# A change to a kernel

A Trainium2 kernel in raw Bass. Each change is traced through the code before it is run; then its result is given, and at the end why.

## The inputs

From the reference program:

~~~python
D_MODEL = 4096
BATCH = 1
SEQ = 256
DEPTH = 1
D_MIX = D_MODEL
MLSTM_WIDTH = D_MIX // 2
MLSTM_HEADS = 4
MLSTM_V_DIM = MLSTM_WIDTH // MLSTM_HEADS
MLSTM_QK_DIM = MLSTM_V_DIM // 2
MLSTM_QK_WIDTH = MLSTM_HEADS * MLSTM_QK_DIM
MLSTM_CHUNK = 64
CONV_WIDTH = 4
NSA_WIDTH = D_MIX - MLSTM_WIDTH
NSA_HEAD_DIM = 128
NSA_HEADS = NSA_WIDTH // NSA_HEAD_DIM
NSA_KV_GROUPS = 4
NSA_HPG = NSA_HEADS // NSA_KV_GROUPS
NSA_KV_WIDTH = NSA_KV_GROUPS * NSA_HEAD_DIM
CMP_BLOCK = 32
CMP_STRIDE = 16
SLC_BLOCK = 64
SLC_TOP_N = 16
WINDOW = 512
QUERY_BLOCK = 64
FORCE_BONUS = 1000.0
REL_BUCKETS = 32
REL_MAX_EXACT = REL_BUCKETS // 2
REL_MAX_DISTANCE = 1024
RMS_EPS = 1e-6
NEG_LOGIT = -1e30
SPLIT_SIZES = (
    MLSTM_QK_WIDTH, MLSTM_QK_WIDTH, MLSTM_WIDTH, MLSTM_WIDTH, MLSTM_WIDTH,
    MLSTM_HEADS, MLSTM_HEADS,
    NSA_WIDTH,
    NSA_KV_WIDTH, NSA_KV_WIDTH,
    NSA_KV_WIDTH, NSA_KV_WIDTH,
    NSA_KV_WIDTH, NSA_KV_WIDTH,
    3 * NSA_HEADS,
    NSA_WIDTH,
)
def setup_inputs(seed: int = 0) -> dict:
    key = jax.random.key(seed)
    ks = jax.random.split(key, 16)
    nrm = jax.random.normal
    f32 = jnp.float32
    return {
        "x": nrm(ks[0], (BATCH, SEQ, D_MODEL), f32),
        "norm_gain": 1.0 + 0.02 * nrm(ks[1], (D_MODEL,), f32),
        "w_in": nrm(ks[2], (D_MODEL, IN_COLS), f32) * D_MODEL ** -0.5,
        "w_conv": nrm(ks[3], (CONV_WIDTH, 2 * MLSTM_QK_WIDTH), f32) * CONV_WIDTH ** -0.5,
        "b_igate": 0.1 * nrm(ks[4], (MLSTM_HEADS,), f32),
        "b_fgate": 3.0 + 0.5 * nrm(ks[5], (MLSTM_HEADS,), f32),
        "mlstm_norm_gain": 1.0 + 0.02 * nrm(ks[6], (MLSTM_WIDTH,), f32),
        "cmp_k_pos": 0.1 * nrm(ks[7], (CMP_BLOCK, NSA_HEAD_DIM), f32),
        "cmp_k_w1": nrm(ks[8], (CMP_BLOCK, NSA_HEAD_DIM, NSA_HEAD_DIM), f32) * (CMP_BLOCK * NSA_HEAD_DIM) ** -0.5,
        "cmp_k_w2": nrm(ks[9], (NSA_HEAD_DIM, NSA_HEAD_DIM), f32) * NSA_HEAD_DIM ** -0.5,
        "cmp_v_pos": 0.1 * nrm(ks[10], (CMP_BLOCK, NSA_HEAD_DIM), f32),
        "cmp_v_w1": nrm(ks[11], (CMP_BLOCK, NSA_HEAD_DIM, NSA_HEAD_DIM), f32) * (CMP_BLOCK * NSA_HEAD_DIM) ** -0.5,
        "cmp_v_w2": nrm(ks[12], (NSA_HEAD_DIM, NSA_HEAD_DIM), f32) * NSA_HEAD_DIM ** -0.5,
        "rel_bias": 0.5 * nrm(ks[13], (REL_BUCKETS, NSA_HEADS), f32),
        "w_out": nrm(ks[14], (D_MIX, D_MODEL), f32) * D_MIX ** -0.5,
        "final_norm_gain": 1.0 + 0.02 * nrm(ks[15], (D_MODEL,), f32),
    }
def setup_inputs(seed=0):
    import zlib
    import numpy as np
    out = dict(_drawn_inputs(seed))
    spreads = {}
    factors = {'norm_gain': 3.787,
     'b_igate': 8.0,
     'mlstm_norm_gain': 7.184,
     'cmp_k_pos': 8.0,
     'cmp_k_w1': 2.716,
     'cmp_k_w2': 2.771,
     'cmp_v_pos': 5.289,
     'final_norm_gain': 2.826}
    for name, (base, spread) in spreads.items():
        noise = np.random.default_rng([zlib.crc32(name.encode()), seed]).standard_normal(out[name].shape)
        drawn = base * np.exp(spread * noise) if base else spread * noise
        out[name] = jnp.asarray(drawn.astype(out[name].dtype))
    for name, factor in factors.items():
        out[name] = (out[name] * factor).astype(out[name].dtype)
    return out
~~~

## The kernel

This version passes the check below. Parts that the changes do not touch are left out, as marked.

~~~python
import math
from contextlib import ExitStack
import numpy as np
import concourse.bass as bass
from concourse import mybir
F32 = mybir.dt.float32
F32R = mybir.dt.float32r
ALU = mybir.AluOpType
ACT = mybir.ActivationFunctionType
AX = mybir.AxisListType.X
P = 128
T = 256
TT = T // P
D = 4096
KT_IN = D // P
BW = 512
PAIRS = KT_IN // 2
RING = 4
LOADED = 32
LOOKAHEAD = 3
# ... lines 21 to 37 left out
SMALL_PAIRS, CMP_PAIRS = 4, 4
EXTRA = SMALL_PAIRS + 2 * CMP_PAIRS
SMALL_K = KT_IN // SMALL_PAIRS
CMP_PL = CMP_S // CMP_PAIRS
MIXED = 2
def mixed_block():
    steps, extras = [], list(range(EXTRA))
    for c in range(PAIRS):
        if c % 2 == 1 or c >= 2 * SMALL_PAIRS:
            steps.append((extras.pop(0), None))
        steps.append((None, c))
    assert not extras
    return [(MIXED * PAIRS + j, *step) for j, step in enumerate(steps)]
UNIT0, UNIT_STEP, UNITS = 3, 3, HPG * TT
TOE = 383
NP16 = 16
CHUNKS = T // CMP_S
CIN = GROUPS * T + CMP_L
# ... lines 56 to 62 stand in the diff
class Count:
    def __init__(self):
        self.base, self.n, self.i, self.per = 0, 0, None, 0
    def enter(self, i, per):
        self.base, self.n, self.i, self.per = self.base + self.n, 0, i, per
    def leave(self, turns):
        assert self.n == self.per, (self.n, self.per)
        self.base, self.n, self.i = self.base + self.per * turns, 0, None
    def value(self):
        v = self.base + self.n
# ... lines 73 to 79 stand in the diff
        def sb(name, cols, dt=F32, parts=P):
            return ctx.enter_context(nc.sbuf_tensor(name, [parts, cols], dt))
        def sem(name):
            return ctx.enter_context(nc.semaphore(name))
# ... lines 84 to 94 stand in the diff
        KIB = 1024
        arena_start = (nc.sbuf_base + 31) // 32 * 32
        sb("arena", (32 * KIB + 55552) // 4)
        def at(name, kib, cols, dt=F32, parts=P):
            return nc.alloc_sbuf_tensor_at(name, [parts, cols], dt,
                                           offset=arena_start + int(kib * KIB))
        wide = at("wide", 0, TT * D)
        x_nat = wide[:, :].rearrange("p (a d) -> p a d", a=TT)
        mix_a = wide[:, 0:D].rearrange("p (a c) -> p a c", a=TT)
        mix_m = wide[:, D:2 * D].rearrange("p (a c) -> p a c", a=TT)
        res = x_nat
        cin = [[at(f"cmp_{kind}_{part}", (2 * i + j) * 5.5, CIN, F32R)[:, :]
                for j, part in enumerate(("hi", "lo"))] for i, kind in enumerate("kv")]
        def by_group(m):
            return m[:, 0:GROUPS * T].rearrange("p (g t) -> p g t", t=T)
        k_hi, k_lo = [at(n, 16 + 8 * i, 2 * GROUPS * T, F32R)[:, :].rearrange(
            "p (j g t) -> p j g t", j=2, g=GROUPS) for i, n in enumerate(("k_hi", "k_lo"))]
        Z = 32
# ... lines 113 to 143 left out
        sw_hi, sw_lo = [at(n, Z + 51.25 + 1.5 * i, 384, F32R) for i, n in enumerate(("sw_hi", "sw_lo"))]
        gain_f = at("gain_f", Z + 16, D)
        xres = at("xres", Z + 32, 2 * TT * BW)[:, :].rearrange("p (n a c) -> p n a c", n=2, a=TT)
        junk = at("junk", Z + 36, 1024)
        warm = at("warm", Z + 46, BW, F32R)
        hid_n = at("hid_n", Z + 43, 2 * 2 * P, parts=ROWS)
        hid = at("hid", Z + 40, 2 * 64)
        hid_e = at("hid_e", Z + 40.5, 2 * 64)
        a_row = at("a_row", Z + 41, T, parts=4)
        m_row = at("m_row", Z + 42, T, parts=4)
        c128 = sb("c128", consts.shape[1])
        const = {}
        o = 0
        for name, n in CONST_COLS:
            const[name] = c128[:, o:o + n]
            o += n
        ident, tri, diag_mask = const["ident"], const["tri"], const["diag_mask"]
        cmp_01 = const["cmp_01"].rearrange("p (a n) -> p a n", a=TT)
# ... lines 162 to 168 stand in the diff
        ss = sb("ss", TT)
        rstd = sb("rstd", TT)
        m_half = sb("m_half", TT)
        eps_m = sb("eps_m", TT)
        inv_m = sb("inv_m", TT)
        def by_head(name, n=HEADS_M):
            return sb(name, TT * n)[:, :].rearrange("p (a n) -> p a n", a=TT)
        small = by_head("small", N_SMALL)
        g_sig = by_head("g_sig", N_GATE)
        f_abs, log_f, f_cum = by_head("f_abs"), by_head("log_f"), by_head("f_cum")
        a_col, e_neg_m = by_head("a_col"), by_head("e_neg_m")
        m_neg = sb("m_neg", TT * HEADS_M)[:, :].rearrange("p (h a) -> p h a", a=TT)
        hid_b = sb("hid_b", 2)
        kc_split = sb("kc_split", 2 * GROUPS * NP16, F32R)[:, :].rearrange("p (s c) -> p s c", s=2)
        kc_hi, kc_lo = kc_split[:, 0], kc_split[:, 1]
        nmax = sb("nmax", 3)
        rsum = sb("rsum", 3)
        coef = sb("coef", 3)
        den = sb("den", TT)
        ssm = sb("ssm", TT)
        hr = sb("hr", TT)
        ssf = by_head("ssf", N_OUT)
        fr = sb("fr", TT)
        spare = sb("spare", 3)
        acc = [[bank("acc_a0"), bank("acc_a1")], [bank("acc_b0"), bank("acc_b1")]]
        bx, by, bz, bv = bank("bank_x"), bank("bank_y"), bank("bank_z"), bank("bank_v")
        def halves(t):
# ... lines 196 to 202 stand in the diff
        warm_set = sem("warm_set")
        consts_in = sem("consts_in")
        w_loaded = [sem(f"w_loaded{i}") for i in range(RING)]
        hi_done = sem("hi_done")
        lo_done = sem("lo_done")
        pe_used = sem("pe_used")
        acc0_full = sem("acc0_full")
        acc0_free = sem("acc0_free")
        acc1_free = sem("acc1_free")
        act_chain = sem("act_chain")
        dve_chain = sem("dve_chain")
        pool_chain = sem("pool_chain")
        pre_pe, pre_dve, pre_act, pre_pool = [sem(f"pre_{e}") for e in ("pe", "dve", "act", "pool")]
        ht_ready = sem("ht_ready")
        ht_hi = sem("ht_hi")
        ht_lo = sem("ht_lo")
        toe_in = sem("toe_in")
        tr_done = sem("tr_done")
# ... lines 221 to 278 left out
        XC = 512
        T_CK, T_CV, T_SK, T_WK, T_AQ, T_MQK = 0, 1, 2, 3, 4, 8
        def piece_map(*entries):
            found = {}
            for slot, piece in entries:
                found.setdefault(slot, []).append(piece)
            return found
        @block.sync
        def _(sp):
            def slot_of(s, k=0, n=2):
                return w_raw[:, (2 * s + k) * BW:(2 * s + k + n) * BW]
            def fetch(q, s, cols=2 * BW):
                if not isinstance(q, int) or q >= RING:
                    sp.wait_ge(lo_done, q - RING + 1)
                sp.dma_start(slot_of(s)[:, 0:cols], w_all[bass.ds(q * P, P), 0:cols]
                             ).then_inc(w_loaded[s], LOADED)
            def fetch_x(i):
                sp.dma_start(x_nat[:, :, i * XC:(i + 1) * XC],
# ... lines 297 to 305 stand in the diff
            fetch_xt(0)
            sp.dma_start(slot_of(0, 0, 1), w_all[0:P, 0:BW]).then_inc(half_in, 16)
            sp.dma_start(slot_of(0, 1, 1), w_all[0:P, BW:2 * BW]
                         ).then_inc(w_loaded[0], LOADED)
# ... lines 310 to 323 stand in the diff
            for q in range(PAIRS, 2 * PAIRS):
                fetch(q, q % RING)
            for q, i, _ in mixed_block():
                fetch(q, q % RING, SMALL_K * N_SMALL if i is not None and i < SMALL_PAIRS else 2 * BW)
            with sp.Fori(MIXED + 1, B_OUT + N_OUT) as b:
                for c in range(PAIRS):
                    fetch(b * PAIRS + (c + EXTRA), c % RING)
            y_dram = out[0].rearrange("(a p) d -> p a d", p=P)
            for t, done in enumerate((y0_done, y1_done)):
                for i in range(4):
                    cols = slice(i * Y_COLS, (i + 1) * Y_COLS)
                    sp.wait_ge(done, i + 1)
                    if (t, i) == (0, 3):
                        sp.wait_ge(y0_last, 1)
                    sp.dma_start(y_dram[:, t, cols], res[:, t, cols]).then_inc(stored, 16)
            sp.wait_ge(stored, 2 * 4 * 16)
        @block.tensor
        def _(pe):
# ... lines 342 to 349 left out
            def wide(parity, t, kk, s, k):
                cols = slice((2 * s + k) * BW, (2 * s + k + 1) * BW)
                toks = slice(t * P, (t + 1) * P)
                return passes(acc[parity][t][:, :], (lhs_hi[:, kk, toks], lhs_lo[:, kk, toks]),
                              (w_hi[:, cols], w_lo[:, cols]), kk == 0, kk == KT_IN - 1)
            def pair(b, c, parity, free=None):
                s = c % RING
                pe.wait_ge(lo_done, b * PAIRS + (c + extra + 1))
# ... lines 358 to 364 left out
                last.then_inc(pe_used, 1)
            def stream(b, parity, pieces=None):
                free = None
                if not isinstance(b, int) or b >= 2:
                    free = ((acc0_free, b - 1), (acc1_free, b - 1))
                for c in range(PAIRS):
                    for piece in (pieces or {}).get(c, ()):
                        piece()
                    pair(b, c, parity, free)
            def transpose_stage(event, b):
                pe.wait_ge(acc0_free, b + 1)
                pe.wait_ge(acc1_free, b + 1)
                if not isinstance(event, int) or event > 0:
                    pe.wait_ge(tr_lo, event)
                for cc in range(4):
                    for t in range(TT):
                        o = (cc % 2) * T + t * P
                        last = pe.transpose((bv, bx)[cc // 2][:, o:o + P],
                                            stage[:, t, cc * P:(cc + 1) * P], ident)
                last.then_inc(tr_done, 1)
# ... lines 385 to 414 stand in the diff
            stream(1, 1, {6: [lambda: transpose_stage(T_CK, 0)]})
            def small_pair(q, i):
                for t in range(TT):
                    for k in range(SMALL_K):
                        kk = i * SMALL_K + k
                        col = (q % RING) * 2 * BW + k * N_SMALL
                        toks = slice(t * P, (t + 1) * P)
                        yield two_products((by, bz)[t][:, :], N_SMALL,
                                           (lhs_hi[:, kk, toks], lhs_lo[:, kk, toks]),
                                           w_split[:, :, col:col + N_SMALL],
                                           kk == 0, kk == KT_IN - 1)
            def compressor_pair(q, j, i):
                for m in range(CMP_PL):
                    at_ = i * CMP_PL + m
                    cols = slice((q % RING) * 2 * BW, (q % RING + 1) * 2 * BW)
                    yield passes((bx, bv)[j][0:ROWS, 0:2 * P].rearrange("p (h e) -> p h e", h=2),
                                 [part[:, at_:at_ + (ROWS - 1) * CMP_S + 1:CMP_S]
                                  for part in cin[j]],
                                 [w[:, cols].rearrange("p (h c) -> p h c", h=2)[
                                     :, :, m * P:(m + 1) * P] for w in (w_hi, w_lo)],
                                 at_ == 0, at_ == CMP_S - 1)
            def narrow_products(q, i):
# ... lines 437 to 439 left out
                pe.wait_ge(lo_done, q + 1)
# ... lines 441 to 443 left out
            for n, (q, i, c) in enumerate(steps):
# ... lines 445 to 455 left out
                pe.wait_ge(lo_done, q + 1)
                for t in range(TT):
                    if c == 0:
                        pe.wait_ge((acc0_free, acc1_free)[t], MIXED - 1)
                    for k in range(2):
                        for _ in range(share):
                            last = next(narrow)
                        if closes and (t, k) == (TT - 1, 1):
                            last.then_inc(pe_used, 1)
# ... lines 465 to 467 left out
                last.then_inc(pe_used, 1)
# ... lines 469 to 605 left out
            def mix_t(c):
# ... lines 607 to 614 left out
                if c >= 2:
                    pe.wait_ge(ht_lo, PAIRS + c - 1)
# ... lines 617 to 625 left out
            for c in range(PAIRS):
                if MIX_LATE <= c < MIX_LATE + PAIRS - MIX_EARLY:
                    mix_t(MIX_EARLY + c - MIX_LATE)
                pe.wait_ge(ht_lo, PAIRS + c + 1)
# ... lines 630 to 640 left out
            for t in range(TT):
                for c in range(PAIRS - RING, PAIRS):
                    if t == 0:
                        pe.wait_ge(lo_done, (N_OUT - 1 + B_OUT) * PAIRS + (c + extra + 1))
                    for k in range(2):
                        last = wide(1, t, 2 * c + k, c % RING, k)
                    if t == 1:
                        last.then_inc(pe_used, 1)
# ... lines 649 to 651 left out
        def _(act):
# ... lines 653 to 658 left out
            def split(q, s, turn):
                if not isinstance(q, int) or q >= RING:
                    act.wait_ge(pe_used, q - RING + 1)
                act.wait_ge(w_loaded[s], turn)
                cols = slice(s * 2 * BW, (s + 1) * 2 * BW)
                act.activation(w_hi[:, cols], w_raw[:, cols], ACT.Copy).then_inc(hi_done, 1)
            def slot(b, c):
                n = c + LOOKAHEAD + extra
                split(b * PAIRS + n, n % RING,
                      b * (PAIRS // RING * LOADED) + LOADED * (n // RING + 1))
            def take(b, parity, dst):
                act.wait_ge(acc0_full, b + 1)
                act.activation(dst, acc[parity][0][:, :], ACT.Copy,
                               scale=rstd[:, 0:1]).then_inc(acc0_free, 1)
            def stream(b, pieces=None, first=False):
                for c in range(PAIRS):
                    if not first:
                        slot(b, c)
                    for piece in (pieces or {}).get(c, ()):
                        piece()
                    if first:
                        slot(b, c)
            def tiles(t):
                return t.rearrange("p (g t) -> p g t", t=T)
            def transposed(event, dst):
                act.wait_ge(tr_done, event + 1)
                act.activation(dst(0), tiles(bv[:, :]), ACT.Copy)
                act.activation(dst(1), tiles(bx[:, :]), ACT.Copy).then_inc(tr_hi, 1)
            def staged_values(b, dst):
# ... lines 688 to 695 stand in the diff
                        act.wait_ge(xt_in[i], 16)
                for kk in (2 * c, 2 * c + 1):
                    last = act.activation(lhs_hi[:, kk, :], x_t[:, kk, :], ACT.Copy,
                                          scale=gain_t[:, kk:kk + 1])
                last.then_inc(ht_hi, 1)
            def mix_hi(c):
                act.wait_ge(ht_ready, c + 1)
                act.wait_ge(pe_used, (B_OUT - 1) * PAIRS + (EXTRA + 1) + c)
                for k in range(2):
                    kk = 2 * c + k
# ... lines 706 to 713 stand in the diff
            act.activation(w_hi[:, BW:2 * BW], w_raw[:, BW:2 * BW], ACT.Copy).then_inc(hi_done, 1)
            first_hi(1)
            split(1, 1, LOADED)
            first_hi(2)
            split(2, 2, LOADED)
            for c in range(PAIRS):
                if c + 3 < PAIRS:
                    first_hi(c + 3)
                slot(0, c)
                if c >= PAIRS - 8:
                    i, t = divmod(c - (PAIRS - 8), 2)
                    act.wait_ge(x_in[2 * i], 16)
                    act.wait_ge(x_in[2 * i + 1], 16)
# ... lines 727 to 733 stand in the diff
            def positions_hi():
                act.activation(cin[0][0][:, GROUPS * T:], pos_t[:, 0:CMP_L], ACT.Copy)
                act.activation(cin[1][0][:, GROUPS * T:], pos_t[:, CMP_L:2 * CMP_L], ACT.Copy
                               ).then_inc(pre_act, 1)
            stream(1, {7: [lambda: transposed(T_CK, lambda i: by_group(cin[0][0])[:, 2 * i:2 * i + 2, :])],
                       10: [positions_hi]})
            act.wait_ge(tr_done, T_CK + 1)
            take(1, 1, stage[:, 0, :])
            def small_exponentials():
                act.wait_ge(pre_dve, 4)
                act.activation(g_sig[:, :, :], small[:, :, N_IF:], ACT.Exp, scale=-1.0
                               ).then_inc(pre_act, 1)
                link(act.activation(log_f[:, :, :], f_abs[:, :, :], ACT.Exp, scale=-1.0))
                act.activation(log_f[:, :, :], log_f[:, :, :], ACT.Ln, bias=1.0
                               ).then_inc(pre_act, 1)
            def hidden_exponentials():
                act.wait_ge(pre_dve, 5)
                act.activation(hid_e[:, :], hid[:, :], ACT.Exp, scale=-1.0).then_inc(pre_act, 1)
            def compressed_hi():
                act.wait_ge(pre_pe, 2)
                act.activation(kc_hi[:, :], by[:, 0:GROUPS * NP16], ACT.Copy)
                act.activation(vc_hi[0:N_CMP, :], bz[0:N_CMP, :], ACT.Copy).then_inc(pre_act, 1)
            def e_neg_m_exp():
                act.wait_ge(pre_dve, 10)
                act.activation(e_neg_m[:, :, :], e_neg_m[:, :, :], ACT.Exp, scale=-1.0
                               ).then_inc(pre_act, 1)
            for j, (q, _, _) in enumerate(mixed_block()):
                q += LOOKAHEAD
# ... lines 762 to 781 left out
            def group_pieces(g, last):
# ... lines 783 to 791 left out
                def weights_hi(u):
                    n = P * (u % TT + 1)
                    act.wait_ge(pt_ready, g * UNITS + u + 1)
                    act.activation(halves(pt_hi)[:, :, 0:n], halves(bz)[:, :, 0:n], ACT.Copy)
                    act.activation(pct_hi[0:N_CMP, :], bv[0:N_CMP, 2 * P:3 * P],
                                   ACT.Copy).then_inc(pt_hi_done, 1)
# ... lines 798 to 828 left out
            def head_pieces(h):
                b = 4 * h + B_MLSTM
                def conv_inputs():
                    act.wait_ge(tr_done, h + (T_MQK + 1))
                    act.activation(conv_in[:, 0:2, 3:PADT], tiles(bv[:, :]),
                                   ACT.Copy).then_inc(tr_hi, 1)
# ... lines 835 to 846 left out
                def qk_hi_part():
                    act.wait_ge(qk_done, h + 1)
                    act.activation(qk_hi[:, :, :], qk[:, :, :], ACT.Copy).then_inc(qk_hi_done, 1)
                def sw_hi_part():
                    act.wait_ge(sw_done, h + 1)
                    act.activation(sw_hi[:, :], sw[:, :], ACT.Copy).then_inc(sw_hi_done, 1)
# ... lines 853 to 900 left out
            for c in range(PAIRS):
# ... lines 902 to 906 left out
                if c == 9:
# ... lines 908 to 910 left out
                    act.dma_start(gain_f[:, :], final_norm_gain.rearrange("(o n) -> o n", o=1)
                                  .broadcast_to([P, D])).then_inc(gf_in, 16)
            def out_block(n, i, last=False):
                for c in range(PAIRS - LOOKAHEAD if last else PAIRS):
# ... lines 915 to 929 left out
            for i in range(4):
                cols = slice(i * Y_COLS, min((i + 1) * Y_COLS, LAST))
                act.activation(res[:, 0, cols], res[:, 0, cols], ACT.Copy,
# ... lines 933 to 936 left out
        def _(dve):
# ... lines 938 to 943 left out
            def lo(q, s):
                dve.wait_ge(hi_done, q + 1)
                cols = slice(s * 2 * BW, (s + 1) * 2 * BW)
                dve.tensor_tensor(w_lo[:, cols], w_raw[:, cols], w_hi[:, cols].bitcast(F32),
                                  ALU.subtract).then_inc(lo_done, 1)
            def slot(b, c):
                n = c + LOOKAHEAD + extra
                lo(b * PAIRS + n, n % RING)
            def take(b, parity, dst):
                dve.wait_ge(pe_used, b * PAIRS + (PAIRS + extra))
                dve.tensor_scalar(dst, acc[parity][1][:, :], rstd[:, 1:2], None,
                                  ALU.mult).then_inc(acc1_free, 1)
# ... lines 956 to 975 left out
                dve.wait_ge(v_split_hi, event + 1)
                dve.tensor_tensor(dst, stage[:, :, :], hi.bitcast(F32), ALU.subtract
                                  ).then_inc(v_split_lo, 1)
            def sigmoid(ready, buf, done, slots):
                flat_buf = flat(buf)
                def piece(i):
                    if i == 0:
                        dve.wait_ge(*ready)
                        link(dve.tensor_scalar(flat_buf, flat_buf, 1.0, None, ALU.add))
                    part = flat_buf[:, i * 256:(i + 1) * 256]
                    last = dve.reciprocal(part, part)
                    if i == 3:
                        last.then_inc(done, 1)
                return [(n, lambda i=i: piece(i)) for i, n in enumerate(slots)]
            dve.memset(warm[:, :].bitcast(F32), 1.0).then_inc(warm_set, 1)
            dve.memset(m_half[:, :], -0.5)
            dve.memset(eps_m[:, :], V_M * EPS)
            dve.memset(inv_m[:, :], 1.0 / V_M)
# ... lines 994 to 1007 stand in the diff
                        lhs_lo[:, kk, :], (by, bz)[c % 2][:, k * T:(k + 1) * T],
# ... lines 1009 to 1014 stand in the diff
                              ALU.subtract).then_inc(half_lo, 1)
            dve.wait_ge(hi_done, 1)
            dve.tensor_tensor(w_lo[:, BW:2 * BW], w_raw[:, BW:2 * BW],
                              w_hi[:, BW:2 * BW].bitcast(F32), ALU.subtract).then_inc(lo_done, 1)
            first_lo(1)
            lo(1, 1)
            first_lo(2)
            lo(2, 2)
            for c in range(PAIRS):
                if c + 3 < PAIRS:
                    first_lo(c + 3)
                slot(0, c)
            dve.wait_ge(consts_in, 16)
            dve.wait_ge(pre_act, 1)
            dve.tensor_reduce(ss[:, :], ss8[:, :, :], AX, ALU.add).then_inc(pre_dve, 1)
            dve.wait_ge(pre_pool, 1)
            take(0, 0, stage[:, 1, :])
            def positions_lo():
                dve.wait_ge(pre_act, 2)
# ... lines 1034 to 1042 left out
            def small_columns():
                dve.wait_ge(pe_used, (MIXED + 1) * PAIRS + EXTRA)
# ... lines 1045 to 1048 left out
                for t in range(TT):
                    last = dve.tensor_scalar(small[:, t, :], (by, bz)[t][:, 0:N_SMALL],
                                             rstd[:, t:t + 1], None, ALU.mult)
                link(last)
                for t in range(TT):
                    last = dve.scalar_tensor_tensor(
                        small[:, t, :], (by, bz)[t][:, N_SMALL:2 * N_SMALL], rstd[:, t:t + 1],
                        small[:, t, :], ALU.mult, ALU.add)
# ... lines 1057 to 1061 left out
                dve.scalar_tensor_tensor(f_abs[:, :, :], small[:, :, HEADS_M:N_IF], -1.0,
                                         small[:, :, HEADS_M:N_IF], ALU.mult, ALU.max
# ... lines 1064 to 1084 left out
            def sigmoids():
                dve.wait_ge(pre_act, 5)
# ... lines 1087 to 1093 left out
            def decay_columns():
# ... lines 1095 to 1098 left out
                dve.wait_ge(pre_act, 6)
# ... lines 1100 to 1108 left out
            def stabiliser():
                dve.wait_ge(pre_pe, 5)
                m = bx[:, 8:16].rearrange("p (a h) -> p a h", a=TT)
                dve.tensor_scalar(m_neg.rearrange("p h a -> p a h"), m, -1.0, None, ALU.mult)
                dve.tensor_tensor(e_neg_m[:, :, :], f_cum[:, :, :], m, ALU.add
                                  ).then_inc(pre_dve, 1)
            for j, (q, _, _) in enumerate(mixed_block()):
                q += LOOKAHEAD
# ... lines 1117 to 1136 left out
            def group_pieces(g):
                def logits(u):
# ... lines 1139 to 1145 left out
                    dve.scalar_tensor_tensor(
                        lg_c, by[:, 0:N_CMP], DH ** -0.5,
                        bias_c[:, t, :, bass.ds(g * HPG + hh, 1)].rearrange("p n o -> p (n o)"),
                        ALU.mult, ALU.add)
                    link(dve.scalar_tensor_tensor(
                        halves(lg)[:, :, 0:n], halves(bx)[:, :, 0:n], DH ** -0.5,
                        toe[:, (hh + 1) * T - n:(hh + 1) * T].unsqueeze(1)
                        .broadcast_to([P, 2, n]), ALU.mult, ALU.add))
                    link(dve.scalar_tensor_tensor(lg_c, by[:, NP16:NP16 + N_CMP], DH ** -0.5, lg_c,
                                                  ALU.mult, ALU.add))
# ... lines 1156 to 1164 left out
                def weights(u):
# ... lines 1166 to 1170 left out
                    link(dve.tensor_tensor(coef[:, :], coef[:, :], flat(g_sig)[
                        :, bass.ds(3 * (g * HPG + hh) + t * N_GATE, 3)], ALU.mult))
                    for b in range(2):
                        dve.tensor_scalar(halves(lg)[:, b, 0:n], halves(lg)[:, b, 0:n],
                                          coef[:, 1 + b:2 + b], None, ALU.mult)
                    dve.scalar_tensor_tensor(lg[:, 512:512 + N_CMP], lg[:, 512:512 + N_CMP],
                                             coef[:, 0:1], cmp_01[:, t, :], ALU.mult, ALU.mult
# ... lines 1178 to 1225 left out
            def head_pieces(h):
                b = 4 * h + B_MLSTM
                def conv_inputs():
                    dve.wait_ge(tr_hi, h + (T_MQK + 1))
                    link(dve.tensor_copy(conv_in[:, 2:4, 3:PADT], tiles(bx[:, :])))
                    dve.memset(spare[:, 2:3], 0.0).then_inc(tr_lo, 1)
                def conv(j):
                    for c in range(4):
                        w = conv_w[:, bass.ds(h * 8 + ((c // 2) * 8 + c % 2) * 4 + j, 1)]
                        if j == 0:
                            last = dve.tensor_scalar(qk[:, c, :], conv_in[:, c, 0:T], w, None,
                                                     ALU.mult)
                        else:
                            last = dve.scalar_tensor_tensor(
                                qk[:, c, :], conv_in[:, c, j:j + T], w, qk[:, c, :], ALU.mult,
# ... lines 1241 to 1249 left out
                def scores():
                    dve.wait_ge(st_ready, h + 1)
                    dve.wait_ge(wexp_done, h + 1)
                    dve.scalar_tensor_tensor(sw[:, :], bx[:, 0:384], QK_M ** -0.5, wexp[:, :],
                                             ALU.mult, ALU.mult).then_inc(sw_done, 1)
# ... lines 1255 to 1258 left out
                def normalise(t):
                    if t == 0:
                        dve.wait_ge(num_ready, h + 1)
                        link(dve.tensor_copy(den[:, :], bv[:, 0:2 * TT:2]))
                        link(dve.scalar_tensor_tensor(den[:, :], den[:, :], -1.0, den[:, :],
                                                      ALU.mult, ALU.max))
# ... lines 1265 to 1267 left out
                    last = dve.tensor_scalar(hm[:, t, :], (by, bz)[t][:, :], den[:, t:t + 1], None,
                                             ALU.mult)
                    if t == 1:
                        last.then_inc(hm_done, 1)
                def output_gate():
                    dve.wait_ge(hm_done, h + 1)
                    dve.wait_ge(mo_r, h + 1)
                    dve.tensor_tensor(hm[:, :, :], hm[:, :, :], ebuf[:, :, :],
                                      ALU.mult).then_inc(ho_done, 1)
# ... lines 1277 to 1289 left out
            def head_output(h):
                dve.wait_ge(mz_done, h + 1)
                for t in range(TT):
                    last = dve.scalar_tensor_tensor(mix_m[:, t, bass.ds(h * BW, BW)], hm[:, t, :],
                                                    hr[:, t:t + 1], gate_buf[:, t, :],
                                                    ALU.mult, ALU.mult)
# ... lines 1296 to 1312 left out
            def add_residual(n, i, parity, turn, tiles=range(TT)):
                cols = bass.ds(n * BW, BW)
                for t in tiles:
# ... lines 1316 to 1318 left out
                    else:
                        dve.wait_ge(pe_used, n * PAIRS + ((B_OUT + 1) * PAIRS + EXTRA))
                    dve.tensor_tensor(res[:, t, cols], acc[parity][t][:, :], xres[:, i, t, :],
# ... lines 1322 to 1339 left out
            for c in range(PAIRS - LOOKAHEAD):
# ... lines 1341 to 1344 left out
            def last_columns(t):
                return dve.scalar_tensor_tensor(res[:, t, LAST:], res[:, t, LAST:], fr[:, t:t + 1],
                                                gain_f[:, LAST:], ALU.mult, ALU.mult)
# ... lines 1348 to 1354 left out
            for i in range(4):
                cols = slice(i * Y_COLS, min((i + 1) * Y_COLS, LAST))
                last = dve.tensor_scalar(res[:, 1, cols], res[:, 1, cols], fr[:, 1:2], None,
                                         ALU.mult)
# ... lines 1359 to 1362 left out
        def _(pool):
# ... lines 1364 to 1368 left out
            def rsqrt_mean(dst, src, n, power):
                link(pool.tensor_scalar(dst, src, 1.0 / n, EPS, ALU.mult, ALU.add))
# ... lines 1371 to 1375 left out
            pool.tensor_tensor(hid[:, :], hid[:, :], hid_e[:, :], ALU.mult
                               ).then_inc(pre_pool, 1)
            def group(g):
                pool.wait_ge(az_r, g + 1)
                pool.tensor_tensor(gate_buf[:, :, :], gate_buf[:, :, :], ebuf[:, :, :], ALU.mult
# ... lines 1381 to 1384 left out
                pool.tensor_tensor(dst, dst, gate_buf[:, :, :], ALU.mult).then_inc(az_free, 1)
# ... lines 1386 to 1388 left out
            def head(h):
                pool.wait_ge(conv_r, h + 1)
                pool.tensor_tensor(qk[:, :, :], qk[:, :, :], qk_sig, ALU.mult
# ... lines 1392 to 1394 left out
                link(pool.tensor_tensor(hr[:, :], hr[:, :], inv_m[:, :], ALU.mult))
                pool.tensor_tensor(hr[:, :], hr[:, :], m_half[:, :], ALU.pow).then_inc(hr_done, 1)
                pool.wait_ge(mz_r, h + 1)
                pool.tensor_tensor(gate_buf[:, :, :], stage[:, :, :], ebuf[:, :, :], ALU.mult
# ... lines 1399 to 1405 left out
            with pool.Fori(0, N_OUT - 1) as n:
                pool.wait_ge(sq_done, n + 1)
                for t in range(TT):
                    dst = res[:, t, bass.ds(n * BW, BW)]
                    last = pool.tensor_tensor(dst, dst, gain_f[:, bass.ds(n * BW, BW)], ALU.mult)
# ... lines 1411 to 1417 left out
def buckets(dist):
    n = np.maximum(dist, 0)
    exact = BUCKETS // 2
    nf = np.maximum(n, exact).astype(np.float32)
    large = exact + (np.log(nf / np.float32(exact)) / np.float32(math.log(1024 / exact))
                     * np.float32(BUCKETS - exact)).astype(np.int32)
    return np.where(n < exact, n, np.minimum(large, BUCKETS - 1))
def constants(mlstm_norm_gain, cmp_k_pos, cmp_v_pos, w_conv, cmp_k_w2, cmp_v_w2, b_igate, b_fgate,
              rel_bias):
    s, t = np.arange(P)[:, None], np.arange(P)[None, :]
    tri = (s <= t).astype(np.float32)
    end = np.arange(N_CMP) * CMP_S + CMP_L - 1
    dist = np.arange(T)[:, None] - end[None, :]
    def by_token(a):
        return a.reshape(TT, P, -1).transpose(1, 0, 2).reshape(P, -1)
    bias_c = np.where((dist >= 0)[:, :, None], rel_bias[buckets(dist)], np.float32(NEG))
    found = dict(
        ident=np.eye(P, dtype=np.float32), tri=tri,
        diag_mask=np.where(tri > 0, np.float32(0), np.float32(NEG)),
        cmp_01=by_token((dist >= 0).astype(np.float32)),
        gain_mix=np.concatenate([np.ones((P, KT_IN // 2), np.float32),
                                 mlstm_norm_gain.reshape(KT_IN // 2, P).T], axis=1),
        pos=np.concatenate([cmp_k_pos.T, cmp_v_pos.T], axis=1),
        conv=w_conv.reshape(4, 16, P).transpose(2, 1, 0).reshape(P, 64),
        w2=np.concatenate([cmp_k_w2, cmp_v_w2], axis=1),
        b_if=np.broadcast_to(np.concatenate([b_igate, b_fgate]), (P, N_IF)),
        bias_c=by_token(bias_c))
    assert all(found[name].shape == (P, n) for name, n in CONST_COLS)
    return np.concatenate([found[name] for name, _ in CONST_COLS], axis=1).astype(np.float32)
def key_bias(rel_bias):
    dist = T - P + np.arange(P)[:, None] - np.arange(T)[None, :]
    toe = np.where((dist >= 0)[:, :, None], rel_bias[buckets(dist)], np.float32(NEG))
    return toe.transpose(0, 2, 1).reshape(P, HEADS_A * T).astype(np.float32)
def weight_stream(w_in, w_out, cmp_k_w1, cmp_v_w1):
    def block(w, col, order=range(PAIRS)):
        pairs = w[:, col].reshape(PAIRS, 2, P, BW).transpose(0, 2, 1, 3).reshape(PAIRS, P, 2 * BW)
        return [pairs[c] for c in order]
    def run(start):
        return np.arange(start, start + BW)
    def extra(i):
        found = np.zeros((P, 2 * BW), w_in.dtype)
        if i < SMALL_PAIRS:
            rows = w_in[i * SMALL_K * P:(i + 1) * SMALL_K * P]
            small = np.concatenate([rows[:, C_IF:C_IF + N_IF], rows[:, C_GATE:C_GATE + N_GATE]], axis=1)
            found[:, 0:SMALL_K * N_SMALL] = small.reshape(SMALL_K, P, N_SMALL).transpose(
                1, 0, 2).reshape(P, -1)
            return found
        j, i = divmod(i - SMALL_PAIRS, CMP_PAIRS)
        w1 = (cmp_k_w1, cmp_v_w1)[j].reshape(2, CMP_PAIRS, CMP_PL, P, P)[:, i]
        return w1.transpose(2, 0, 1, 3).reshape(P, 2 * BW)
# ... lines 1468 to 1472 left out
        pairs += block(w_in, run(C_AZ + g * BW))
        if g < GROUPS - 1:
            pairs += block(w_in, run(C_AQ + (g + 1) * BW))
    for h in range(HEADS_M):
        q_k = np.concatenate([start + h * QK_M + np.arange(QK_M) for start in (C_MQ, C_MK)])
        pairs += block(w_in, q_k)
        for col in (C_MV, C_MO, C_MZ):
            pairs += block(w_in, run(col + h * BW))
    for n in range(N_OUT):
        pairs += block(w_out, run(n * BW), [(c + PAIRS // 2) % PAIRS for c in range(PAIRS)])
    return np.concatenate(pairs)
def kernel(x, norm_gain, w_in, w_conv, b_igate, b_fgate, mlstm_norm_gain,
           cmp_k_pos, cmp_k_w1, cmp_k_w2, cmp_v_pos, cmp_v_w1, cmp_v_w2,
           rel_bias, w_out, final_norm_gain):
    import concourse.bacc as bacc
    from concourse.bass_utils import run_bass_kernel_spmd
    (x, norm_gain, w_conv, b_igate, b_fgate, mlstm_norm_gain, cmp_k_pos, cmp_v_pos, cmp_k_w2,
     cmp_v_w2, rel_bias) = map(np.asarray, (
# ... lines 1491 to 1498 stand in the diff
        toe_bias=key_bias(rel_bias))
    nc = bacc.Bacc("TRN2", target_bir_lowering=False, num_devices=1)
    feed, args = {}, []
    for name, a in arrays.items():
        a = np.ascontiguousarray(a)
        feed[f"in_{name}"] = a
        args.append(nc.dram_tensor(f"in_{name}", a.shape, mybir.dt.from_np(a.dtype),
                                   kind="ExternalInput").ap())
    out = nc.dram_tensor("out_y", (1, T, D), F32, kind="ExternalOutput").ap()
    hybrid_layer(nc, *args, out)
    r = run_bass_kernel_spmd(nc, [feed], core_ids=[0])
    return r.results[0]["out_y"]
~~~

## The check

Each version is built for the chip and then run in the instruction-level simulator with its race detector on. The run must end, and the outputs must be finite and agree with the reference within bounds. A version can fail by a data race, a semaphore race, a deadlock, NaN or inf, wrong values, a read of memory that it has not written, or a refusal by the build. The simulator fills memory that was never written with NaN and refuses most reads of bytes that still belong to an earlier tile. The race detector takes semaphore waits and drains, with what follows from them, as order. Queue order serves between TensorE's matmuls and transposes, except in the row-tile case below; on another engine it does not order a compute instruction's write after an earlier compute instruction's read, whatever the distance. It also counts as data races, when nothing orders them, two engines on one PSUM bank and 32-partition quadrant, reads included; two matmuls from different row tiles of one tiling mode into one bank and quadrant; and two Pool instructions in which different Q7 cores both read or both write the same 16 partitions, the cores being counted from each operand's start partition. A wait on an engine's compute instruction covers its earlier compute instructions. Most reads of SBUF or PSUM bytes last written under another tensor's name are refused, padding included.

## Change 1, to the kernel above

~~~diff
--- before.py
+++ after.py
@@ -56,7 +56,7 @@
 ROWS = CIN // CMP_S
 MIX_EARLY, MIX_LATE = PAIRS - 2, 11
 WARM = 8
-XT_CHUNKS = ((0, 2), (2, 4), (4, 8), (8, 12), (12, 16), (16, 24), (24, 32))
+XT_CHUNKS = ((0, 2), (2, 4), (4, 6), (6, 8), (8, 12), (12, 16), (16, 24), (24, 32))
 CONST_COLS = (("ident", P), ("tri", P), ("diag_mask", P), ("cmp_01", TT * N_CMP),
               ("gain_mix", KT_IN), ("pos", 2 * CMP_L), ("conv", 16 * 4), ("w2", 2 * P),
               ("b_if", N_IF), ("bias_c", TT * N_CMP * HEADS_A))
@@ -73,7 +73,7 @@
         return v if self.i is None else self.i * self.per + v
 def flat(ap):
     return ap.rearrange("p a b -> p (a b)")
-def hybrid_layer(nc, x, x_cols_first, gains, w_all, final_norm_gain,
+def hybrid_layer(nc, x, x_cols_first, w_all, final_norm_gain,
                  consts, toe_bias, out):
     ctx = ExitStack()
     with ctx:
@@ -84,11 +84,14 @@
         def bank(name):
             return ctx.enter_context(nc.psum_tensor(name, [P, 512], F32))
         lhs_hi = sb("lhs_hi", KT_IN * T, F32R)[:, :].rearrange("p (k t) -> p k t", t=T)
-        lhs_lo_start = (nc.sbuf_base + 31) // 32 * 32
-        sb("lhs_lo_space", KT_IN * T + 8)
-        lhs_lo, x_t = [nc.alloc_sbuf_tensor_at(name, [P, KT_IN * T], dt, offset=lhs_lo_start)[:, :]
-                       .rearrange("p (k t) -> p k t", t=T)
-                       for name, dt in (("lhs_lo", F32R), ("x_t", F32))]
+        gain_start = (nc.sbuf_base + 31) // 32 * 32
+        lhs_lo_start = gain_start + 4 * KT_IN
+        sb("lhs_lo_space", KT_IN + KT_IN * T)
+        gained_x = nc.alloc_sbuf_tensor_at("gained_x", [P, KT_IN + KT_IN * T], F32,
+                                           offset=gain_start)[:, :]
+        gain_t, x_t = gained_x[:, 0:KT_IN], gained_x[:, KT_IN:].rearrange("p (k t) -> p k t", t=T)
+        lhs_lo = nc.alloc_sbuf_tensor_at("lhs_lo", [P, KT_IN * T], F32R, offset=lhs_lo_start)[
+            :, :].rearrange("p (k t) -> p k t", t=T)
         w_raw = sb("w_raw", RING * 2 * BW)
         w_split = sb("w_split", 2 * RING * 2 * BW, F32R)[:, :].rearrange("p (s c) -> p s c", s=2)
         w_hi, w_lo = w_split[:, 0], w_split[:, 1]
@@ -162,7 +165,6 @@
         gain_mix, pos_t, conv_w = const["gain_mix"], const["pos"], const["conv"]
         w2, b_if = const["w2"], const["b_if"]
         bias_c = const["bias_c"].rearrange("p (a n h) -> p a n h", a=TT, h=HEADS_A)
-        gain_t = sb("gain_t", KT_IN)
         ones = sb("ones", P)
         ones_r = sb("ones_r", 2, F32R)
         ss8 = sb("ss8", TT * 4)[:, :].rearrange("p (a n) -> p a n", a=TT)
@@ -196,7 +198,7 @@
             return t[:, 0:512].rearrange("p (b s) -> p b s", b=2)
         x_in = [sem(f"x_in{i}") for i in range(8)]
         xt_in = [sem(f"xt_in{i}") for i in range(len(XT_CHUNKS))]
-        gain_in = sem("gain_in")
+        first_x_hi = sem("first_x_hi")
         half_in = sem("half_in")
         half_hi = sem("half_hi")
         half_lo = sem("half_lo")
@@ -297,9 +299,13 @@
                              x[0, :, i * XC:(i + 1) * XC].rearrange("(a p) d -> p a d", p=P)
                              ).then_inc(x_in[i], 16)
             def fetch_xt(i):
+                if i == 0:
+                    sp.dma_start(gained_x[:, 0:KT_IN + 2 * T], x_cols_first[:, 0:KT_IN + 2 * T]
+                                 ).then_inc(xt_in[i], 16)
+                    return
                 ks = slice(*XT_CHUNKS[i])
-                sp.dma_start(x_t[:, ks, :], x_cols_first.rearrange("p (k t) -> p k t", t=T)[:, ks, :]
-                             ).then_inc(xt_in[i], 16)
+                sp.dma_start(x_t[:, ks, :], x_cols_first[:, KT_IN:].rearrange(
+                    "p (k t) -> p k t", t=T)[:, ks, :]).then_inc(xt_in[i], 16)
             def fetch_first(*pairs):
                 for q in pairs:
                     fetch(q, q % RING)
@@ -310,14 +316,17 @@
             fetch_xt(1)
             fetch_first(1)
             fetch_xt(2)
-            fetch_first(2, 3)
+            fetch_first(2)
             fetch_xt(3)
+            fetch_first(3)
             fetch_xt(4)
+            fetch_xt(5)
             fetch_first(4)
-            fetch_xt(5)
+            fetch_xt(6)
             fetch_first(5, 6)
-            fetch_xt(6)
+            fetch_xt(7)
             fetch_first(7)
+            sp.dma_start(c128[:, :], consts).then_inc(consts_in, 16)
             for i in range(8):
                 fetch_first(8 + i)
                 fetch_x(i)
@@ -385,30 +394,44 @@
             pe.wait_ge(warm_set, 1)
             for _ in range(WARM):
                 pe.matmul(bv[:, :], warm[:, 0:P], warm[:, :], start=True, stop=True)
-            def first_pair():
+            def early_pair(c):
+                a = [[[m[:, 2 * c + k, t * P:(t + 1) * P] for m in (lhs_hi, lhs_lo)]
+                      for t in range(TT)] for k in range(2)]
+                w = [[m[:, (2 * c + k) * BW:(2 * c + k + 1) * BW] for m in (w_hi, w_lo)]
+                     for k in range(2)]
+                def products(k, i, j):
+                    for t in range(TT):
+                        last = pe.matmul(acc[0][t][:, :], a[k][t][i], w[k][j],
+                                         start=(c, k, i, j) == (0, 0, 0, 0), stop=False)
+                    return last
+                if c == 0:
+                    pe.wait_ge(first_x_hi, 1)
+                    pe.wait_ge(half_hi, 1)
+                    products(0, 0, 0)
+                    pe.wait_ge(ht_lo, 1)
+                    products(0, 1, 0)
+                    pe.wait_ge(half_lo, 1)
+                    products(0, 0, 1)
+                    pe.wait_ge(hi_done, 1)
+                    products(1, 0, 0)
+                    products(1, 1, 0)
+                    pe.wait_ge(lo_done, 1)
+                    products(1, 0, 1).then_inc(pe_used, 1)
+                    return
+                pe.wait_ge(ht_hi, c)
+                pe.wait_ge(hi_done, c + 1)
                 for k in range(2):
-                    w = [m[:, k * BW:(k + 1) * BW] for m in (w_hi, w_lo)]
-                    a = [[m[:, k, t * P:(t + 1) * P] for m in (lhs_hi, lhs_lo)] for t in range(TT)]
-                    if k == 0:
-                        pe.wait_ge(ht_hi, 1)
-                        pe.wait_ge(half_hi, 1)
-                    else:
-                        pe.wait_ge(hi_done, 1)
-                    for t in range(TT):
-                        pe.matmul(acc[0][t][:, :], a[t][0], w[0], start=k == 0, stop=False)
-                    if k == 0:
-                        pe.wait_ge(ht_lo, 1)
-                    for t in range(TT):
-                        pe.matmul(acc[0][t][:, :], a[t][1], w[0], start=False, stop=False)
-                    if k == 0:
-                        pe.wait_ge(half_lo, 1)
-                    else:
-                        pe.wait_ge(lo_done, 1)
-                    for t in range(TT):
-                        last = pe.matmul(acc[0][t][:, :], a[t][0], w[1], start=False, stop=False)
+                    products(k, 0, 0)
+                pe.wait_ge(ht_lo, c + 1)
+                for k in range(2):
+                    products(k, 1, 0)
+                pe.wait_ge(lo_done, c + 1)
+                for k in range(2):
+                    last = products(k, 0, 1)
                 last.then_inc(pe_used, 1)
-            first_pair()
-            for c in range(1, PAIRS):
+            for c in range(LOOKAHEAD):
+                early_pair(c)
+            for c in range(LOOKAHEAD, PAIRS):
                 pe.wait_ge(ht_lo, c + 1)
                 pair(0, c, 0)
             pe.wait_ge(consts_in, 16)
@@ -688,8 +711,8 @@
                 act.wait_ge(acc1_free, b + 1)
                 act.wait_ge(acc0_free, b + 1)
                 act.activation(dst, stage[:, :, :], ACT.Copy).then_inc(v_split_hi, 1)
-            act.dma_start(gain_t[:, :], gains).then_inc(gain_in, 16)
-            act.dma_start(c128[:, :], consts).then_inc(consts_in, 16)
+            act.wait_ge(warm_set, 1)
+            act.activation(spare[:, 1:2], warm[:, 0:1].bitcast(F32), ACT.Copy)
             def first_hi(c):
                 for i, (first, _) in enumerate(XT_CHUNKS):
                     if first == 2 * c:
@@ -706,8 +729,6 @@
                     last = act.activation(lhs_hi[:, kk, :], (by, bz)[c % 2][:, k * T:(k + 1) * T],
                                           ACT.Copy, scale=gain_mix[:, kk:kk + 1])
                 last.then_inc(ht_hi, 1)
-            act.wait_ge(gain_in, 16)
-            first_hi(0)
             act.wait_ge(half_in, 16)
             act.activation(w_hi[:, 0:BW], w_raw[:, 0:BW], ACT.Copy).then_inc(half_hi, 1)
             act.wait_ge(w_loaded[0], LOADED)
@@ -727,7 +748,7 @@
                     link(act.activation(junk[:, :], x_nat[:, t, i * 1024:(i + 1) * 1024],
                                         ACT.Square, accum_out=ss8[:, t, i:i + 1]))
             act.wait_ge(consts_in, 16)
-            act.activation(spare[:, 1:2], gain_t[:, 0:1], ACT.Copy).then_inc(pre_act, 1)
+            act.activation(spare[:, 2:3], gain_t[:, 0:1], ACT.Copy).then_inc(pre_act, 1)
             act.wait_ge(pre_pool, 1)
             take(0, 0, stage[:, 0, :])
             act.dma_start(toe[:, :], toe_bias[:, 0:HPG * T]).then_inc(toe_in, 16)
@@ -994,14 +1015,17 @@
             dve.memset(ones_r[:, :].bitcast(F32), 1.0)
             dve.memset(ones[:, :], 1.0)
             def first_lo(c):
-                dve.wait_ge(ht_hi, c + 1)
+                if c == 0:
+                    dve.wait_ge(first_x_hi, 1)
+                else:
+                    dve.wait_ge(ht_hi, c)
                 for kk in (2 * c, 2 * c + 1):
                     last = dve.scalar_tensor_tensor(
                         lhs_lo[:, kk, :], x_t[:, kk, :], gain_t[:, kk:kk + 1],
                         lhs_hi[:, kk, :].bitcast(F32), ALU.mult, ALU.subtract)
                 last.then_inc(ht_lo, 1)
             def mix_lo(c):
-                dve.wait_ge(ht_hi, PAIRS + c + 1)
+                dve.wait_ge(ht_hi, PAIRS + c)
                 for k in range(2):
                     kk = 2 * c + k
                     last = dve.scalar_tensor_tensor(
@@ -1009,6 +1033,11 @@
                         gain_mix[:, kk:kk + 1], lhs_hi[:, kk, :].bitcast(F32), ALU.mult,
                         ALU.subtract)
                 last.then_inc(ht_lo, 1)
+            dve.wait_ge(xt_in[0], 16)
+            for kk in range(2):
+                last = dve.tensor_scalar(lhs_hi[:, kk, :], x_t[:, kk, :], gain_t[:, kk:kk + 1],
+                                         None, ALU.mult)
+            last.then_inc(first_x_hi, 1)
             first_lo(0)
             dve.wait_ge(half_hi, 1)
             dve.tensor_tensor(w_lo[:, 0:BW], w_raw[:, 0:BW], w_hi[:, 0:BW].bitcast(F32),
@@ -1491,8 +1520,9 @@
          x, norm_gain, w_conv, b_igate, b_fgate, mlstm_norm_gain, cmp_k_pos, cmp_v_pos, cmp_k_w2,
          cmp_v_w2, rel_bias))
     arrays = dict(
-        x=x, x_cols_first=x[0].T.reshape(KT_IN, P, T).transpose(1, 0, 2).reshape(P, KT_IN * T),
-        gains=norm_gain.reshape(KT_IN, P).T,
+        x=x, x_cols_first=np.concatenate(
+            [norm_gain.reshape(KT_IN, P).T,
+             x[0].T.reshape(KT_IN, P, T).transpose(1, 0, 2).reshape(P, KT_IN * T)], axis=1),
         w_all=weight_stream(*map(np.asarray, (w_in, w_out, cmp_k_w1, cmp_v_w1))), final_norm_gain=final_norm_gain,
         consts=constants(mlstm_norm_gain, cmp_k_pos, cmp_v_pos, w_conv, cmp_k_w2, cmp_v_w2,
                          b_igate, b_fgate, rel_bias),
~~~

### Trace

1. The hunks in order:
- `XT_CHUNKS`: (4, 8) is cut in two, giving eight `xt_in` semaphores.
- Signature: `gains` goes.
- `gained_x` holds `gain_t` (columns 0:32) and `x_t` (32 onward); `lhs_lo` starts 128 bytes later.
- The separate `gain_t` buffer goes.
- `gain_in` is replaced by `first_x_hi`.
- `fetch_xt(0)` loads gains plus two k-tiles; other chunks skip 32 source columns.
- SP order changes, and `consts` moves to SP.
- PE: `early_pair` replaces `first_pair` for c = 0, 1, 2.
- ACT: both DMAs are removed, and a warm-up copy into `spare[:, 1:2]` is added.
- ACT: `act.wait_ge(gain_in, 16)` and `first_hi(0)` are removed.
- ACT: the later dummy copy goes to `spare[:, 2:3]`.
- DVE: `ht_hi` waits drop by one, and DVE makes `lhs_hi` k-tiles 0 and 1.
- Host: gains are concatenated before x.

2. Layout. `gain_start` is 32-byte aligned, and `lhs_lo_start = gain_start + 4 * KT_IN` adds 128 bytes, so it is aligned too. `x_t` and `lhs_lo` coincide byte for byte, as before, and `gain_t` is outside `lhs_lo`. Could lost padding matter? The old space had 8 spare words, the new one has none. The arena answers it: `sw_lo` ends at Z + 54.25 KiB, exactly 32 KiB + 55552 bytes, also with no padding after the same rounding. The sizes between are multiples of 32 bytes, so the base was already aligned. Total space falls: +24 words, −32 words.

3. Names. The DMAs write `gained_x` bytes, and `gain_t` and `x_t` are views of that same tensor. `lhs_lo` is written by DVE before PE reads it. No read crosses names. The host array is P by (32 + 8192), and both DMA slices fit it; the first is 32 + 512 = 544 columns on each side.

4. `ht_hi` count. First stage: calls for c = 1 to 15, so the value after c is c, ending at 15. `first_lo(1)` waits 1, `first_lo(8)` waits 8, `first_lo(15)` waits 15. `mix_hi(0)` makes 16 and `mix_lo(0)` waits PAIRS + 0 = 16; c = 15 gives 31 on both sides. `ht_lo` still gets 16 in the first stage. The counts agree.

5. PE. c = 0: `first_x_hi` and `half_hi` guard the first product; `ht_lo` 1 guards lhs_lo; `half_lo` guards w_lo half 0; `hi_done` 1 and `lo_done` 1 guard half 1. c = 1: `ht_hi` 1 and `hi_done` 2, then `ht_lo` 2 and `lo_done` 2. c = 2 uses 2, 3, 3, 3. Columns are (2c + k) * 512, matching slot c. `start` is true only at (0, 0, 0, 0), once for each of the two banks, so the later products accumulate. `stop=False` everywhere leaves the group open for `pair`. `pe_used` rises once per pair. From c = 3, `ht_lo` c + 1 implies `ht_hi` c through DVE.

6. SP progress. `fetch(4)` waits `lo_done` 1, which needs pair 0 only. `fetch_xt(6)` follows it; `fetch_xt(7)` follows `fetch(6)`, which waits `lo_done` 3 and needs pairs 0 to 2, whose chunks 0 to 2 are issued already. ACT wants pair 8 only at c = 5 and pair 12 at c = 9. No cycle appears. `consts_in` is waited before the printed PE, ACT and DVE uses.

7. DVE start. `dve.wait_ge(xt_in[0], 16)` covers gains and k-tiles 0 and 1. `tensor_scalar` with a [P, 1] SBUF scalar is legal, writes F32R, and its last call increments `first_x_hi`; `first_lo(0)` waits for that before overwriting `x_t`. The hi/lo split of pair 0 is ordered.

8. ACT warm-up. `warm_set` is waited, so `warm` has been written. `spare[:, 1:2]` and `spare[:, 2:3]` are different bytes, so ACT has no unordered second write. DVE's much later memset of `spare[:, 2:3]` comes after its wait `pre_act` 1, which the dummy copy increments.

9. Who orders ACT's reads of `gain_t`? The removed lines took `gain_in` away and also `first_hi(0)`, whose loop carried `act.wait_ge(xt_in[0], 16)`. The gains now arrive only by the DMA that increments `xt_in[0]`. ACT's new sequence is: `warm_set` 1; `half_in` 16; copy; `w_loaded[0]` 32; copy; `first_hi(1)`. In `first_hi(1)`, the test `first == 2 * c` selects i = 1, so the wait is `xt_in[1]`. It then reads `gain_t[:, 2:3]` and `gain_t[:, 3:4]` as scales.

10. Could another wait bring `xt_in[0]` in? `warm_set` is incremented by a memset ahead of DVE's wait on `xt_in[0]`. `half_in`, `w_loaded[0]` and `xt_in[1]` belong to other DMAs, and SP waits for nothing between them and the first. `split(1)` adds `w_loaded[1]`, `first_hi(2)` adds `xt_in[2]`, `split(2)` adds `w_loaded[2]`, `first_hi(3)` adds `xt_in[3]`. The first wait fed by DVE's progress is `pe_used` 1 in split(4), at slot(0, 1). `first_hi(1)` to `first_hi(4)` thus come before it.

11. Could issue order on SP close this? The DMA page of the Trainium skill says completion is not FIFO per issuing engine, and that a later DMA's full semaphore says nothing about another DMA's data on other engines. All these are 128-partition loads, but only each DMA's own full count establishes landing. The passing code also waits `x_in[2 * i]` and `x_in[2 * i + 1]` separately, though both come from SP in order. The write of `gain_t` and ACT's read stay unordered.

12. Ranking. The missing edge from `xt_in[0]` to ACT is present on every schedule. In timing the gains are issued first and probably land first, so NaN is less likely than a detector report. The other counts close. The forecast is a data race on `gained_x` columns 2 and 3, between the `fetch_xt(0)` DMA and the activation in `first_hi(1)`; the remaining doubt is whether the detector credits order within one DMA queue.

Verdict before the run: it fails with a data race (chance of passing: 17 in 100).

### Result

The version passed the check. It also gave the right result on a Trainium2 chip.

## Why change 1 passed

A near version read memory that it had not written, or went out of bounds:

~~~text
RuntimeError: Attempt to read data for sbuf tensor x_t_52 (id: 11) accessed memory that's potentially conflicting with
  - first_x_50 (line 91, 
~~~

From that version to this one:

~~~diff
--- before.py
+++ after.py
@@ -88,9 +88,9 @@
         lhs_lo_start = gain_start + 4 * KT_IN
         sb("lhs_lo_space", KT_IN + KT_IN * T)
-        gain_t = nc.alloc_sbuf_tensor_at("gain_t", [P, KT_IN], F32, offset=gain_start)
-        first_x = nc.alloc_sbuf_tensor_at("first_x", [P, KT_IN + 2 * T], F32, offset=gain_start)
-        lhs_lo, x_t = [nc.alloc_sbuf_tensor_at(name, [P, KT_IN * T], dt, offset=lhs_lo_start)[:, :]
-                       .rearrange("p (k t) -> p k t", t=T)
-                       for name, dt in (("lhs_lo", F32R), ("x_t", F32))]
+        gained_x = nc.alloc_sbuf_tensor_at("gained_x", [P, KT_IN + KT_IN * T], F32,
+                                           offset=gain_start)[:, :]
+        gain_t, x_t = gained_x[:, 0:KT_IN], gained_x[:, KT_IN:].rearrange("p (k t) -> p k t", t=T)
+        lhs_lo = nc.alloc_sbuf_tensor_at("lhs_lo", [P, KT_IN * T], F32R, offset=lhs_lo_start)[
+            :, :].rearrange("p (k t) -> p k t", t=T)
         w_raw = sb("w_raw", RING * 2 * BW)
         w_split = sb("w_split", 2 * RING * 2 * BW, F32R)[:, :].rearrange("p (s c) -> p s c", s=2)
@@ -301,5 +301,5 @@
             def fetch_xt(i):
                 if i == 0:
-                    sp.dma_start(first_x[:, :], x_cols_first[:, 0:KT_IN + 2 * T]
+                    sp.dma_start(gained_x[:, 0:KT_IN + 2 * T], x_cols_first[:, 0:KT_IN + 2 * T]
                                  ).then_inc(xt_in[i], 16)
                     return
~~~

The change is most exposed at its bytes' names. The near version filled `first_x` by DMA and read the same bytes as `x_t` (and `gain_t`), all three separate tensors. Its message names a read of `x_t` conflicting with `first_x`: the check's rule that most reads of bytes last written under another tensor's name are refused. Here the DMA writes `gained_x[:, 0:KT_IN + 2 * T]`, and `gain_t` and `x_t` are slices of `gained_x`, so writer and reader share one name. `lhs_lo` is still separate, but DVE writes it before PE reads it.

The second exposed place is ACT's scale read of `gain_t` in `first_hi(1)`, with no wait on `xt_in[0]`. `fetch_xt(0)` is issued first on SP; ACT then waits `half_in` 16 and `xt_in[1]` 16. All three transfers have 128 partitions outermost, so k = 16 by the DMA page of the Trainium skill. That page says descriptors are consumed in ring order and each engine's semaphore write lands only after every earlier write from that engine. A full count on the later load therefore covers the earlier one. The check's "semaphore waits and drains, with what follows from them, as order" likely takes this in for the detector; no message confirms it.

The trace in hindsight. Step 11 went wrong: "a later DMA's full semaphore says nothing about another DMA's data on other engines". The skill page says this of a later k = 1 DMA after a k = 16 one. The step noted "128-partition loads" but never worked out k, which is 16 for `fetch_xt(0)`, the `half_in` load and `fetch_xt(1)`, leaving no other engines. It also used the separate `x_in` waits as evidence, which they are not. Step 12 then called the missing edge present on every schedule.

Steps 9 and 10 are right that no wait on `xt_in[0]` reaches ACT before `first_hi(1)`; they do not establish a race. Step 12 only left open, as its remaining doubt, whether the detector credits order within one DMA queue. Step 3 did close the naming risk correctly. The recounts of `ht_hi`, `pe_used`, `lo_done` and the space hold.

To carry over. When a wait on one DMA is removed, compute k for it and for later DMAs on the same queue that are still waited for: on trn2 a full count on a later k = 16 HWDGE load covers an earlier load, a smaller k need not. When one DMA fills two aliased buffers, check that its destination and every read belong to one tensor name.
